# A change to a kernel

A Trainium2 kernel in raw Bass. Each change is traced through the code before it is run; then its result is given, and at the end why.

## The inputs

From the reference program:

~~~python
D_MODEL = 1024
BATCH = 1
SEQ = 512
DEPTH = 1
MEM_LEN = 256
HG_HEADS = 4
HG_KEY_DIM = 128
HG_VAL_DIM = 128
HG_KW = HG_HEADS * HG_KEY_DIM
HG_VW = HG_HEADS * HG_VAL_DIM
HG_CHUNK = 64
ATT_Q_HEADS = 8
ATT_KV_HEADS = 2
ATT_GROUP = ATT_Q_HEADS // ATT_KV_HEADS
ATT_HEAD_DIM = 64
ATT_QW = ATT_Q_HEADS * ATT_HEAD_DIM
ATT_KVW = ATT_KV_HEADS * ATT_HEAD_DIM
WINDOW = 128
ATT_BLOCK = 128
ROPE_THETA = 500000.0
ROT_DIM = ATT_HEAD_DIM // 4
MEM_HEADS = 4
MEM_HEAD_DIM = D_MODEL // MEM_HEADS
D_FF = 2816
CONV_WIDTH = 3
NORM_EPS = 1e-6
IN_SPLITS = (HG_KW, HG_KW, HG_KW, HG_VW, HG_VW, ATT_QW, ATT_KVW, ATT_KVW, D_MODEL, D_MODEL)
IN_COLS = sum(IN_SPLITS)
SPLIT_IDX = [int(c) for c in np.cumsum(IN_SPLITS)[:-1]]
CHUNK = 64
Q_BLOCK = 128
EPS = 1e-6
MLA_HEADS = 8
MLA_NOPE = 64
MLA_ROPE = 32
MLA_V = 64
MLA_Q_RANK = 384
MLA_KV_RANK = 256
ROPE_BASE = 10000.0
MLA_WIDTH = MLA_HEADS * MLA_V
DSA_HEADS = 8
DSA_HEAD_DIM = 64
DSA_WIDTH = DSA_HEADS * DSA_HEAD_DIM
def setup_inputs(seed=0):
    out = dict(first_inputs(seed))
    for name, value in second_inputs(seed + 1).items():
        if name != "x":
            out[name + "_2"] = value
    return out
def setup_inputs(seed=0):
    import zlib
    import numpy as np
    out = dict(_drawn_inputs(seed))
    spreads = {}
    factors = {'norm_mix': 4.625,
     'lower_bounds': 3.299,
     'hg_norm': 6.87,
     'attn_sink': 8.0,
     'norm_mem': 8.0,
     'norm_mem_kv': 8.0,
     'norm_ffn': 3.68,
     'conv_b': 8.0,
     'final_norm': 2.766,
     'norm_g_2': 4.432,
     'g_q_lat_2': 8.0,
     'g_kv_lat_2': 8.0}
    for name, (base, spread) in spreads.items():
        noise = np.random.default_rng([zlib.crc32(name.encode()), seed]).standard_normal(out[name].shape)
        drawn = base * np.exp(spread * noise) if base else spread * noise
        out[name] = __import__('jax').numpy.asarray(drawn.astype(out[name].dtype))
    for name, factor in factors.items():
        out[name] = (out[name] * factor).astype(out[name].dtype)
    return out
~~~

## The kernel

This version passes the check below. Parts that the changes do not touch are left out, as marked.

~~~python
from contextlib import ExitStack
import numpy as np
import concourse.bass as bass
from concourse import mybir
F32, F32R, I32 = mybir.dt.float32, mybir.dt.float32r, mybir.dt.int32
ACT = mybir.ActivationFunctionType
ALU = mybir.AluOpType
AX = mybir.AxisListType
P = 128
S = 512
ST = S // P
D = 1024
DC = D // P
# ... lines 14 to 21 left out
HALF = P // 2
# ... lines 23 to 29 left out
RUN = 32
# ... lines 31 to 33 left out
FF = 2816
FC = FF // P
# ... lines 36 to 40 left out
REL_BUCKETS = 32
REL_MAX = 128
TOEP = 640
# ... lines 44 to 56 left out
STREAM = [
# ... lines 58 to 66 left out
    ("a_mix", MIX), ("b_mix", MIX), ("out2", [1] * DC),
# ... lines 68 to 78 left out
    at, n = {}, 0
    for name, count in table:
        at[name] = n
        n += count
    return at, n
def q_turn(c):
    return FIRST["q_turn"] + c if c < 2 else FIRST["q_turn2"] + c - 2
def g_r(c):
    return FIRST["g_rest"] + c - 1 if c else FIRST["g_first"]
# ... lines 88 to 93 stand in the diff
ADDED, _ = running([(n, CHUNKS[n] - 1) for n in NORMS])
TURNED, _ = running([(f"head{h}", 1) for h in range(HG_HEADS)] + [("v_a", 1)] + [(f"mem{h}", 2) for h in range(MEM_HEADS)]
                    + [("v_b", 4)])
SILU, _ = running([("q_r", 4), ("g_r", 4), ("z_a", 4), ("z_b", 4)])
HALF_DONE, _ = running([("rec_mix", DC // 2), ("att_mix", DC // 2), ("uq", 3), ("ukv_k", 3), ("ukv_v", 3),
                        ("a_mix", DC // 2), ("b_mix", DC // 2)])
# ... lines 100 to 104 left out
KINDS = {
    "window": dict(heads=[0, 4, 1, 5, 2, 6, 3, 7], keys=band, per_round=8, banks=1, out="att", group=2),
    "memory": dict(heads=list(range(MEM_HEADS)), keys=lambda i: (0, 2), per_round=4, banks=2, out="mem_out", group=1),
# ... lines 108 to 110 left out
KINDS["window"]["serves"] = [(1, slice(0, S)), (0, slice(0, 2 * P)), (2, slice(P, S)), (3, slice(2 * P, S))]
KINDS["memory"]["serves"] = [(0, slice(0, S)), (1, slice(0, S))]
for _n in ("mla", "dsa"):
    KINDS[_n]["serves"] = [(t, slice(P * t, S)) for t in range(ST)]
# ... lines 115 to 158 left out
def build(nc, stream, xT, memT, pos, vecs, ident_d, const_r, const_a, const_d, sink_d, relb_d, gvec, x1_d, out_d):
    with ExitStack() as ctx:
        def sem(name):
            return ctx.enter_context(nc.semaphore(name))
        top = [1152]
# ... lines 164 to 167 left out
        def place(name, shape, dt=F32, at=None):
            size = 4 * int(np.prod(shape[1:]))
            off = aligned(size) if at is None else at
            assert off + size <= 229344, (name, off + size)
            if at is None:
                top[0] = off + size
            return nc.alloc_sbuf_tensor_at(name, shape, dt, offset=off)
        hT0 = top[0]
        hT = place("hT", [P, DC, S])
# ... lines 177 to 189 left out
        std = place("std", [P, S])
        rstd0 = aligned()
        rstd = place("rstd", [P, S])
        nt0 = aligned()
        nt = place("nt", [P, 2, S])
# ... lines 195 to 234 left out
        top[0] = gla0
# ... lines 236 to 239 left out
        wx0 = top[0]
# ... lines 241 to 250 left out
        mtA = place("mtA", [P, DC, S], at=qa0 - 4 * 12 * S)
        sgA = place("sgA", [P, 4, S], at=qa0 - 4 * 4 * S)
        mgH = place("mgH", [P, DC, S], F32R, at=qa0)
        mgL = place("mgL", [P, DC, S], F32R, at=wx0)
        top[0] = OVER
# ... lines 256 to 262 stand in the diff
        moH = place("moH", [P, DC, S], F32R)
        moL = place("moL", [P, DC, S], F32R)
        mx = place("mx", [P, 4, S])
        mPT = place("mPT", [P, 2, 2, S])
        nomask = place("nomask", [P, MEM])
        assert top[0] <= wx0 + 4 * DC * S
        top[0] = OVER
        aH = place("aH", [P, FC, S], F32R)
        aL = place("aL", [P, FC, S], F32R)
# ... lines 272 to 279 left out
        sums2 = place("sums2", [P, S], at=1775 * 128)
        top[0] = OVER
# ... lines 282 to 284 left out
        gv = place("gv", [8, TOEP])
        relb = place("relb", [REL_BUCKETS, 8])
# ... lines 287 to 294 left out
        d0 = top[0]
        top[0] = late0
        qlat = place("qlat", [P, 3, S])
# ... lines 298 to 302 left out
        qi = place("qi", [P, 2, S], at=d0 + 4 * (4 + 2 + 4 + 2 + 4 + 4 + 6) * S)
        assert top[0] <= d0
        top[0] = d0
# ... lines 306 to 311 left out
        b0 = top[0]
# ... lines 313 to 315 left out
        top[0] = b0
# ... lines 317 to 319 left out
        zb = place("zb", [P, 4, S], at=hT0 + 16 * S)
        top[0] = d0
        toep = place("toep", [P, 4, S])
        ybH = place("ybH", [P, 4, S], F32R)
        ybL = place("ybL", [P, 4, S], F32R)
# ... lines 325 to 331 stand in the diff
        ga = place("ga", [P, DC, S], at=nH0)
        yo = place("yo", [P, ST, D], at=nH0 + 4 * DC * S)
        pair = [ctx.enter_context(nc.psum_tensor(f"pair{i}", [P, 2 * S], F32)) for i in range(4)]
# ... lines 335 to 341 stand in the diff
        def u_low(c):
            return uL[:, c, :] if c < 5 else uLx[:, c - 5, :]
        def c_a(name, a, b):
            return cA[:, AT_A[name] + a:AT_A[name] + b]
        def c_r(name, a=0, b=P):
            return cR[:, AT_R[name] + a:AT_R[name] + b]
        def c_d(name, a, b):
            return cD[:, AT_D[name] + a:AT_D[name] + b]
        landed = [sem(f"landed{i}") for i in range(RAW)]
        high_done = sem("high_done")
        split_done = sem("split_done")
        multiplied = sem("multiplied")
        freed = [sem("freed0"), sem("freed1")]
# ... lines 355 to 360 stand in the diff
        ld_x = [sem(f"ld_input{i}") for i in range(DC // 2)]
        half_done = sem("half_done")
        ld_r, st_x1, ld_x1 = sem("ld_r"), sem("st_x1"), sem("ld_x1")
        dve_own = sem("dve_own")
        sq_made, sq_added, sum_done, std_made, r_made = (
            sem(n) for n in ("sq_made", "sq_added", "sum_done", "std_made", "r_made"))
        v_turned = sem("v_turned")
        nt_made, nh_made, nl_made = sem("nt_made"), sem("nh_made"), sem("nl_made")
        sg_made = sem("sg_made")
        x1_made, gained, y_turned = sem("x1_made"), sem("gained"), sem("y_turned")
        y_left, y_right = sem("y_left"), sem("y_right")
        rot_done, rot_used, rotated = sem("rot_done"), sem("rot_used"), sem("rotated")
        ld_id, mix_diag, mix_wide = sem("ld_id"), sem("mix_diag"), sem("mix_wide")
        f_made, lf_made, lf_turned, lh_made, lft_made, zero_one = (
            sem(n) for n in ("f_made", "lf_made", "lf_turned", "lh_made", "lft_made", "zero_one"))
        dec_done, exp_done, x_made, k_made = (sem(n) for n in ("dec_done", "exp_done", "x_made", "k_made"))
        rep_done, rep_out, kpz_made = sem("rep_done"), sem("rep_out"), sem("kpz_made")
        sc_done, masked, s_made = sem("sc_done"), sem("masked"), sem("s_made")
        cross_done, cross_out, o_done, o_out = (sem(n) for n in ("cross_done", "cross_out", "o_done", "o_out"))
        o_sq, o_sum, o_std, o_diag, o_wide = (sem(n) for n in ("o_sq", "o_sum", "o_std", "o_diag", "o_wide"))
        conv_made, fsg_made = sem("conv_made"), sem("fsg_made")
        a_sc, a_max, a_neg, a_exp, a_prob, a_turn, a_pt, a_pv = (
            sem("a_" + n) for n in ("sc", "max", "neg", "exp", "prob", "turn", "pt", "pv"))
        t_sc, t_relu, t_acc = sem("t_sc"), sem("t_relu"), sem("t_acc")
        gv_done, gv_out = sem("gv_done"), sem("gv_out")
        gains_made, eps_set, uh_made, ul_made = (sem(n) for n in ("gains_made", "eps_set", "uh_made", "ul_made"))
# ... lines 387 to 390 left out
        def _(sp):
            for c in range(0, DC, 2):
                sp.dma_start(hT[:, c:c + 2, :], xT[:, c:c + 2, :]).then_inc(ld_x[c // 2], 16)
# ... lines 394 to 411 left out
        def _(pool):
# ... lines 413 to 415 left out
            def split(r, turn_, n, used, high, low):
# ... lines 417 to 419 left out
                pool.tensor_tensor(tick[:, 1:2], tick[:, 0:1], tick[:, 0:1], ALU.add).then_inc(high_done, 1)
                pool.tensor_scalar(high, ring[:, r, :], 1.0, 0.0, ALU.mult, ALU.add).then_inc(high_done, 1)
# ... lines 422 to 433 left out
        def _(pe):
            mm = nc.tensor.matmul
# ... lines 436 to 442 left out
            def norm_sum(name, width=S):
                pe.wait_ge(sq_added, ADDED[name] + CHUNKS[name] - 1)
                if NORMS.index(name):
                    pe.wait_ge(std_made, NORMS.index(name))
                mm(bank(7)[:, :width], ones[:, :], sums[:, :width], start=True, stop=True).then_inc(sum_done, 1)
# ... lines 448 to 465 left out
            def project_two(stage, xs, inputs):
                g = FIRST[stage]
                outs, slots = [open_bank(g), open_bank(g + 1)], []
                for k, x in enumerate(xs):
                    pe.wait_ge(nl_made, SPLIT[inputs] + k + 1)
# ... lines 471 to 478 left out
            def project(stage, c0, n, xs, width=S, inputs=None):
                for c in range(c0, c0 + n):
                    out = open_bank(FIRST[stage] + c)[:, :width]
                    for k, x in enumerate(xs):
# ... lines 483 to 486 left out
                        elif inputs is not None and c == c0:
                            pe.wait_ge(nl_made, SPLIT[inputs] + k + 1)
# ... lines 489 to 517 left out
            def rotate(name, n, src, raw, perm, at=None, to=None):
# ... lines 519 to 526 left out
                mm(out, perm, src, start=True, stop=True).then_inc(rot_done, 1)
# ... lines 528 to 546 left out
            def token_scales(heads):
                for h in heads:
                    pe.wait_ge(o_diag, h + 1)
                    mm(bank((5, 6, 7, 4)[h]), ones[:, :], kk[:, 1, h, :], start=True, stop=True).then_inc(o_wide, 1)
            def recurrence(beside):
# ... lines 552 to 579 left out
                def tile_decays(h, i):
# ... lines 581 to 584 left out
                    for d, name in enumerate(("Df", "Db")):
                        for x, low in ((lftH, False), (lftL, True)):
                            for g in range(2):
                                rows = slice(HALF * g, HALF * g + HALF)
# ... lines 589 to 591 left out
                def tile_scores(h, i):
# ... lines 593 to 605 left out
                    mm(pair[3][:, P * LEVELS:], kfb[:, cs], qT[:, h, cs], start=True, stop=True).then_inc(sc_done, 1)
# ... lines 607 to 638 left out
                for n in range(2):
                    pe.wait_ge(spreads, n + 1)
                    mm(bank(6 + n), c_a("pick", 0, P), wide[:, n, :], start=True, stop=True).then_inc(widened, 1)
# ... lines 642 to 678 left out
            def attention(name, terms, value, probs, turned, beside=lambda s: None, tail=lambda n: None):
# ... lines 680 to 707 left out
                def weigh(js):
# ... lines 709 to 711 left out
                    if ST * js[0] % per == 0 and rnd >= ahead:
                        pe.wait_ge(nt_made, k0 + banks * (rnd - ahead + 1))
                    for bk in range(banks):
                        out = bank(6 + (rnd % 2 if banks == 1 else bk))
                        for n_t, (t, qs) in enumerate(kind["serves"]):
                            for j in js:
                                w, rows = value(kind["heads"][j], t, bk)
# ... lines 719 to 806 left out
            def window_terms(h, i, keys):
                rows = slice(64 * (h // 4), 64 * (h // 4) + 64)
                return [(qa[rows, h % 4, P * i:P * i + P], ka[rows, keys])]
            def window_value(h, t, bk):
                rows = slice(64 * (h // 4), 64 * (h // 4) + 64)
                return va[:, t, rows], rows
            def rec_beside(s):
                if s == 0:
                    pe.wait_ge(nl_made, SPLIT["rec"] + 4)
# ... lines 816 to 834 left out
            pe.wait_ge(nl_made, SPLIT["memory"] + DC)
# ... lines 836 to 844 left out
            def mem_terms(h, i, keys):
                if i == 0:
                    for j in (6, 7):
                        out_of_bank(pe, FIRST[f"mem{h}"] + j)
                return [(mq[:, 2 * h + b, P * i:P * i + P], mk[:, 2 * h + b, :]) for b in range(2)]
            def mem_value(h, t, bk):
                return mv[:, t, 256 * h + P * bk:256 * h + P * bk + P], slice(0, P)
            attention("memory", mem_terms, mem_value, mx, mPT, mem_beside)
            project("mem_o", 0, DC, parts(moH, moL, DC), inputs="mem_out")
            project("up", 0, 1, n_parts, inputs="ffn")
            norm_sum("ffn")
            project("up", 1, 2 * FC - 1, n_parts)
            project("down", 0, DC, parts(aH, aL, FC), inputs="hidden")
            u_parts = [(uH[:, k, :], u_low(k)) for k in range(DC)]
            project("q_lat", 0, 1, u_parts, inputs="unscaled")
            pe.wait_ge(sq_added, ADDED["mix2"] + CHUNKS["mix2"] - 1)
            pe.wait_ge(eps_set, 1)
            norm_sum("final")
            mm(bank(6), ones[:, :], sums2[:, :], start=True, stop=False)
# ... lines 864 to 882 stand in the diff
            last.then_inc(rep_done, 1)
            mm(bank(2), c_d("rep_k", 0, P), pk[:, :], start=True, stop=True).then_inc(rep_done, 1)
            mm(bank(3), c_d("rep_r", 0, P), pk[:, :], start=True, stop=True).then_inc(rep_done, 1)
            rotate("second", 0, pk[:, :], FIRST["small"], c_d("rep_p", 0, P), to=6)
            def index_scores(n):
# ... lines 888 to 890 left out
                    pe.wait_ge(t_acc, 4 * n)
                else:
                    pe.wait_ge(rep_out, 3)
                for g in range(4):
                    rows = slice(32 * g, 32 * g + 32)
# ... lines 896 to 903 stand in the diff
            ql, ck = parts(qlH, qlL, 3), parts(ckH, ckL, 2)
            pe.wait_ge(nl_made, SPLIT["q_lat"] + 3)
            halves("uq", lambda s: 2 * s, 3, 3, ql, lambda s: index_scores(3 + s))
            pe.wait_ge(nl_made, SPLIT["c_kv"] + 2)
# ... lines 908 to 914 left out
            for c in range(2):
                rotate("second", 1 + c, qp[:, c, :], FIRST["uq"] + 4 + c, c_d("perm", 0, P))
# ... lines 917 to 937 left out
            def mla_terms(h, i, keys):
                qs = slice(P * i, P * i + P)
                rows = head_rows(h)
# ... lines 941 to 968 left out
            pe.wait_ge(std_made, NORMS.index("out"))
# ... lines 970 to 980 left out
            for i in (2, 3):
                if i == 3:
                    pe.wait_ge(std_made, NORMS.index("out") + 1)
# ... lines 984 to 987 left out
        def _(act):
# ... lines 989 to 1002 left out
            def copy_out(stage, c, dst, cols=None, scale=1.0):
                b, free = product(stage, c)
                A(dst, b if cols is None else cols(b), ACT.Copy, scale=scale).then_inc(free, 1)
            def squares(name, x, ready, width=S, chunks=None):
                for c in range(CHUNKS[name]) if chunks is None else chunks:
# ... lines 1008 to 1014 left out
                    A(sq[:, a % 2, :width] if c else sums[:, :width], x[:, c, :], ACT.Square).then_inc(sq_made, 1)
            def deviation(name, width=S):
                i = NORMS.index(name)
                act.wait_ge(sum_done, i + 1)
                if i:
                    act.wait_ge(r_made, i)
                A(std[:, :width], bank(7)[:, :width], ACT.Sqrt, scale=1.0 / (P * CHUNKS[name]), bias=EPS).then_inc(std_made, 1)
# ... lines 1022 to 1035 left out
            def high(name, c, dst, width=S):
                k = SPLIT[name] + c
                act.wait_ge(nt_made, k + 1)
                A(dst, split_at(k, width), ACT.Copy).then_inc(nh_made, 1)
# ... lines 1040 to 1049 left out
            def head_out(h, j):
                stage = f"head{h}"
                if j < 2:
                    b, free = product(stage, j)
                    A(kk[:, j, h, :], b, ACT.Sigmoid).then_inc(free, 1)
# ... lines 1055 to 1063 left out
            def recurrence(beside):
# ... lines 1065 to 1068 left out
                def logs_high(h):
                    act.wait_ge(lf_turned, h + 1)
                    A(lftH[:, :, :, :].rearrange("p d t k -> p (d t k)"), pair[1][:, :], ACT.Copy).then_inc(lh_made, 1)
# ... lines 1072 to 1100 left out
                A(sinA[:, :], bank(6), ACT.Copy).then_inc(tables, 1)
# ... lines 1102 to 1105 left out
                for h in range(HG_HEADS):
# ... lines 1107 to 1129 left out
                    A(qT[:, h, :], bank(2), ACT.Copy).then_inc(o_out, 1)
# ... lines 1131 to 1133 left out
            def attention(name, probs, turned, dst, sink=False, beside=lambda s: None, tail=lambda n: None):
# ... lines 1135 to 1147 left out
                def turned_probs(x):
# ... lines 1149 to 1153 left out
                    A(turned[:, j % 2, a:b, P * i:P * i + P],
                      bank(4 + u % 2)[:, :P * (b - a)].rearrange("p (t q) -> p t q", q=P), ACT.Copy).then_inc(a_pt, 1)
# ... lines 1156 to 1171 left out
            def mix_out(stage, k, sg, before=None):
                if k % 4 < 2:
# ... lines 1174 to 1179 left out
                    bk, free = product(stage, k)
                    A(sg[:, c % ring, :], bk, ACT.Sigmoid).then_inc(free, 1)
            def merge(stage, sg, dst, name, before, beside=lambda p: None):
                for k in range(16):
                    mix_out(stage, k, sg, before)
                    if k % 4 == 1:
                        beside(k // 4)
                    if k % 4 == 1 and k >= 4:
                        for c in (k // 2 - 2, k // 2 - 1):
                            high(name, c, dst[:, c, :])
                for c in (DC - 2, DC - 1):
                    high(name, c, dst[:, c, :])
# ... lines 1192 to 1197 left out
            squares("mix", hT, lambda c: act.wait_ge(ld_x[c // 2], 16), chunks=range(4))
            act.wait_ge(lb_diff, 1)
            A(lbs[:, 16:32], lbs[:, 16:32], ACT.Exp).then_inc(lb_exp, 1)
            squares("mix", hT, lambda c: act.wait_ge(ld_x[c // 2], 16), chunks=range(4, DC))
            A(warm[:, 0:1], ones[:, 0:1], ACT.Sqrt)
            act.wait_ge(sum_done, 1)
            A(ocol[:, :ST], bank(7)[:, :ST], ACT.Sqrt, scale=1.0 / D, bias=EPS).then_inc(std_made, 1)
# ... lines 1205 to 1236 left out
            attention("window", wx, wPT, attH, sink=True,
                      beside=lambda s: [mix_out("rec_mix", k, sgA) for k in mix_done(s)])
            barrier()
            act.dma_start(memx[:, :, :], memT).then_inc(ld_mem, 16)
            merge("att_mix", sgA, mgH, "merged", "rec_mix",
                  lambda p: squares("memory", memx, lambda c: act.wait_ge(ld_mem, 16), MEM, (2 * p, 2 * p + 1)))
# ... lines 1243 to 1274 left out
            for j in range(FC):
# ... lines 1276 to 1279 left out
                if j >= 1:
                    high("hidden", j - 1, aH[:, j - 1, :])
            high("hidden", FC - 1, aH[:, FC - 1, :])
            act.wait_ge(gains_made, 1)
            for c in range(DC):
                out_of_bank(act, FIRST["down"] + c)
                A(uH[:, c, :], hT[:, c, :], ACT.Copy, scale=g12[:, c:c + 1]).then_inc(uh_made, 1)
                for n, total in ((0, sums), (1, sums2)):
                    a = ADDED["final"] + 2 * (c - 1) + n
                    if c:
                        act.wait_ge(sq_added, a - 1)
                    if c == DC - 1 and n == 0:
                        i = NORMS.index("final")
                        A(warm[:, i:i + 1], ones[:, 0:1], ACT.Sqrt)
                    A(sq[:, a % 2, :] if c else total[:, :], hT[:, c, :], ACT.Square,
                      scale=vcol("final_norm", c) if n else 1.0).then_inc(sq_made, 1)
            act.dma_start(cD[:, :], const_d).then_inc(ld_d, 16)
            act.dma_start(relb[:, :], relb_d).then_inc(ld_d, 16)
# ... lines 1298 to 1310 stand in the diff
            copy_out("q_idx", 1, qi[:, 1, :])
            highs("q_lat", qlH, 3)
            copy_out("small", 0, pk[:, :])
            deviation("c_kv")
            highs("c_kv", ckH, 2)
            sigmoids("z_a", [0])
            act.wait_ge(rep_done, 1)
            A(wtok[:, :, :], bank(4).rearrange("p (t k) -> p t k", k=P)[:, :, 64:64 + IDX_HEADS], ACT.Copy,
              scale=IDXW_SCALE).then_inc(rep_out, 1)
# ... lines 1320 to 1327 stand in the diff
                for half in range(2):
# ... lines 1329 to 1336 stand in the diff
            for s in range(3):
# ... lines 1338 to 1349 stand in the diff
                    copy_out(stage, j, (qb if stage == "q_b" else kb)[:, j, :])
                elif stage == "v_b":
                    value_out(stage, j, vB)
                else:
                    sigmoids(stage, [j])
            for item in DSA_ITEMS[:2]:
                dsa_copy(*item)
            attention("mla", dx, dPT, yaH, beside=lambda s: [dsa_copy(*item) for item in dsa_done(s)],
# ... lines 1358 to 1360 left out
            def load_bias(h, done):
                act.dma_start(toep[:, h % 4, :], bass.AP(gvec.tensor, h * P * TOEP + P - 1, [[TOEP - 1, P], [1, S]])).then_inc(done, 16)
            for h in range(4):
                load_bias(h, ld_toep)
            mix_out("a_mix", 0, sgD)
            mix_out("a_mix", 1, sgD)
            def dsa_beside(s):
# ... lines 1368 to 1370 left out
                for k in mix_done(s):
                    mix_out("a_mix", k, sgD)
            attention("dsa", dx, dPT, ybH, beside=dsa_beside)
            barrier()
            act.dma_start(hT[:, :, :], x1_d).then_inc(ld_x1, 16)
            merge("b_mix", sgD, mg2H, "merged2", "a_mix")
            squares("out", hT, residual("out2"))
            act.wait_ge(sum_done, NORMS.index("out") + 1)
            A(ycol[:, :], bank(0)[:, :ST], ACT.Sqrt, scale=1.0 / D, bias=EPS).then_inc(std_made, 1)
            act.wait_ge(r_made, NORMS.index("out") + 1)
            for i in range(ST):
                act.wait_ge(y_turned, i + 1)
                A(yo[:, i, S:], bank(OUT_BANK[i][1]), ACT.Copy, scale=ycol[:, i:i + 1]).then_inc(y_right, 1)
        @block.vector
        def _(dve):
# ... lines 1386 to 1399 left out
            def open_split(name, c, width=S):
                k = SPLIT[name] + c
                if k >= 2:
                    dve.wait_ge(nl_made, k - 1)
                return split_at(k, width)
            def low(name, c, hi, lo, width=S):
                k = SPLIT[name] + c
                dve.wait_ge(nh_made, k + 1)
                V.tensor_tensor(lo[:, c, :], split_at(k, width), hi[:, c, :].bitcast(F32),
                                ALU.subtract).then_inc(nl_made, 1)
            def accumulate(name, c, width=S):
                a = ADDED[name] + c - 1
                dve.wait_ge(sq_made, SQUARE[name] + c + 1)
                if a:
                    dve.wait_ge(sq_added, a)
                V.tensor_tensor(sums[:, :width], sums[:, :width], sq[:, a % 2, :width], ALU.add).then_inc(sq_added, 1)
# ... lines 1416 to 1434 stand in the diff
            def silu(stage, chunks, dst, scale=None):
                for c in chunks:
                    dve.wait_ge(sg_made, SILU[stage] + c + 1)
                    b, free = product(stage, c)
                    sg = sgb[:, (SILU[stage] + c) % 2, :]
                    if scale is None:
                        V.tensor_tensor(dst[:, c, :], b, sg, ALU.mult).then_inc(free, 1)
                    else:
                        V.scalar_tensor_tensor(out=dst[:, c, :], in0=b, scalar=scale, in1=sg,
                                               op0=ALU.mult, op1=ALU.mult).then_inc(free, 1)
            def rotate(name, n, x, cos, sin, at=None, to=None):
# ... lines 1446 to 1455 left out
                V.tensor_tensor(x, x, part, ALU.add).then_inc(rotated, 1)
            def residual(stage, name, chunks=range(DC), after=lambda c: None):
                for c in chunks:
                    b, free = product(stage, c)
                    V.tensor_tensor(hT[:, c, :], b, hT[:, c, :], ALU.add).then_inc(free, 1)
# ... lines 1461 to 1483 left out
            def recurrence():
# ... lines 1485 to 1489 left out
                def keys(h):
# ... lines 1491 to 1494 left out
                    V.tensor_tensor(kfb[:, :], kk[:, 0, h, :], kk[:, 1, h, :], ALU.add).then_inc(k_made, 1)
# ... lines 1496 to 1541 left out
                def select(h, i):
# ... lines 1543 to 1552 left out
                    V.tensor_reduce(Sg[:, i, P * i:P * i + P], lev[:, :, :].rearrange("p l t -> p t l"),
                                    AX.X, ALU.add).then_inc(s_made, 1)
# ... lines 1555 to 1559 left out
                def queries(h):
                    dve.wait_ge(sg_made, SILU["q_r"] + h + 1)
                    b, free = product(f"head{h}", 2)
                    V.scalar_tensor_tensor(out=qT[:, h, :], in0=b, scalar=HG_SCALE, in1=sgb[:, h % 2, :],
                                           op0=ALU.mult, op1=ALU.mult).then_inc(free, 1)
# ... lines 1565 to 1624 left out
            def normed_output(h):
                out = open_split("rec", h)
                dve.wait_ge(o_wide, h + 1)
                V.tensor_tensor(out, qT[:, h, :], bank((5, 6, 7, 4)[h]), ALU.mult).then_inc(nt_made, 1)
                if h:
                    low("rec", h - 1, recH, recL)
            def rotary_angles():
# ... lines 1632 to 1639 left out
                src = ang[:, None, :].broadcast_to([P, 2, RUN])
                for piece in (PI_A, PI_B, PI_C):
                    own(V.scalar_tensor_tensor(out=rest[:, :, :], in0=turn[:, :, :], scalar=-piece, in1=src,
                                               op0=ALU.mult, op1=ALU.add))
                    src = rest[:, :, :]
# ... lines 1645 to 1654 left out
            def cosines():
                dve.wait_ge(widened, 2)
                V.tensor_scalar(cosA[:, :], bank(7), vcol("still", 0), None, ALU.add).then_inc(tables, 1)
            def attention(name, x_buf, scale, mask, hi, lo, bias=None, sink=False, gate=None,
                          beside=lambda s: None, tail=lambda n: None):
# ... lines 1660 to 1663 left out
                def row_max(x):
# ... lines 1665 to 1670 left out
                    sx, src, by = x_buf[:, u % 4, :w], bank(2 + u % 2)[:, :w], scale
                    if bias is not None:
                        own(V.scalar_tensor_tensor(out=sx, in0=src, scalar=scale, in1=bias(h, i),
                                                   op0=ALU.mult, op1=ALU.add))
                        src, by = sx, 1.0
# ... lines 1676 to 1694 left out
                for s in range(steps + out_lag + 3):
# ... lines 1696 to 1705 left out
                    if 0 <= y < n and y % per == per - 1:
                        rnd = y // per
                        for bk in range(banks):
                            c = rnd * banks + bk
                            out = open_split(kind["out"], c)
                            dve.wait_ge(a_pv, kind["first_head"] + (y + 1) // ST)
                            src = bank(6 + (rnd % 2 if banks == 1 else bk))
                            if gate is None:
                                V.tensor_copy(out, src).then_inc(nt_made, 1)
                            else:
                                V.tensor_tensor(out, src, gate[:, c, :], ALU.mult).then_inc(nt_made, 1)
                    y = group * (s - out_lag - 2) + group - 1
                    if 0 <= y < n and y % per == per - 1:
                        for bk in range(banks):
                            low(kind["out"], (y // per) * banks + bk, hi, lo)
            def mix_branch(stage, c, sg, use):
# ... lines 1722 to 1724 left out
                if c % 2:
                    dve.wait_ge(multiplied, ENDS[g])
                else:
                    dve.wait_ge(half_done, HALF_DONE[stage] + p + 1)
                use(c, bank(g % 2), sg[:, c % sg.shape[1], :], freed[g % 2])
# ... lines 1730 to 1741 stand in the diff
                    beside(p)
                    for c in (2 * p, 2 * p + 1):
                        mix_branch(stage, c, sg, use)
                low(name, DC - 1, hi, lo)
            dve.wait_ge(ld_vec, 16)
            bound_differences()
            accumulate_all("mix")
            lower_bounds()
            dve.wait_ge(std_made, 1)
            V.reciprocal(ocol[:, :ST], ocol[:, :ST]).then_inc(r_made, 1)
            dve.wait_ge(r_made, 1)
            dve.wait_ge(ld_id, 16)
            for i in range(ST):
                last = V.tensor_scalar(rstd[:, P * i:P * i + P], ident[:, :], ocol[:, i:i + 1], None, ALU.mult)
            last.then_inc(mix_diag, 1)
            dve.wait_ge(mix_wide, 1)
            for c in range(DC):
                V.scalar_tensor_tensor(out=open_split("mix", c), in0=hT[:, c, :], scalar=vcol("norm_mix", c), in1=bank(6),
                                       op0=ALU.mult, op1=ALU.mult).then_inc(nt_made, 1)
                if c:
                    low("mix", c - 1, nH, nL)
            low("mix", DC - 1, nH, nL)
# ... lines 1764 to 1780 left out
            attention("window", wx, ATT_SCALE, band_mask, attH, attL, sink=True,
                      beside=lambda s: [first_branch("rec_mix", c, sgA, mtA) for c in branches_done(s)],
                      tail=lambda n: first_branch("rec_mix", 6 + n, sgA, mtA))
            barrier()
            def add_memory(p):
# ... lines 1786 to 1792 stand in the diff
                    out = open_split(name, c)
                    out_of_bank(dve, FIRST[stage] + c)
                    V.tensor_scalar(out, hT[:, c, :], vcol(gain, c), None, ALU.mult).then_inc(nt_made, 1)
                    if c:
                        low(name, c - 1, nH, nL)
                return use
            norm("memory", memx, "norm_mem_kv", mnH, mnL, MEM,
                 lambda c: residual("mix_out", "mem", [c // 2 - 2]) if c in (4, 6) else None)
            scale_queries = with_gain("mix_out", "mem", "norm_mem")
            for c in range(2):
                scale_queries(c)
            residual("mix_out", "mem", range(2, DC), scale_queries)
            low("mem", DC - 1, nH, nL)
            own(V.memset(nomask[:, :], 0.0))
            def mem_query(h, b):
                bk, free = product(f"mem{h}", 4 + 2 * b)
                V.tensor_tensor(mq[:, 2 * h + b, :], bk, rstd[:, :], ALU.mult).then_inc(free, 1)
            inverse("mem")
# ... lines 1811 to 1818 left out
            V.tensor_tensor(g12[:, :], vec[:, VEC["final_norm"]:VEC["final_norm"] + DC],
                            vec[:, VEC["norm_g_2"]:VEC["norm_g_2"] + DC], ALU.mult).then_inc(gains_made, 1)
# ... lines 1821 to 1824 left out
            for j in range(FC):
                w = [vcol("conv_w", 3 * j + t) for t in range(3)]
                x, y = gpad[:, j % 2, :], cv[:, j % 2, :]
                b, free = product("up", 2 * j)
                V.tensor_tensor(x[:, 1:S + 1], b, rstd[:, :], ALU.mult).then_inc(free, 1)
# ... lines 1830 to 1832 left out
                V.scalar_tensor_tensor(out=y, in0=x[:, 2:S + 2], scalar=w[2], in1=y,
                                       op0=ALU.mult, op1=ALU.add).then_inc(conv_made, 1)
# ... lines 1835 to 1837 left out
                out = open_split("hidden", j)
                b, free = product("up", 2 * j + 1)
                V.tensor_tensor(fu[:, j % 2, :], b, sgb[:, j % 2, :], ALU.mult).then_inc(free, 1)
                out_of_bank(dve, FIRST["up"] + 2 * j + 1)
                V.tensor_tensor(out, fu[:, j % 2, :], x[:, 1:S + 1], ALU.mult).then_inc(nt_made, 1)
                if j:
                    low("hidden", j - 1, aH, aL)
            low("hidden", FC - 1, aH, aL)
            V.memset(eps[:, :], EPS).then_inc(eps_set, 1)
            def add_squares(c):
                for n, total in ((0, sums), (1, sums2)):
                    a = ADDED["final"] + 2 * (c - 1) + n
                    dve.wait_ge(sq_made, SQUARE["final"] + 2 * c + n + 1)
                    dve.wait_ge(sq_added, a)
                    V.tensor_tensor(total[:, :], total[:, :], sq[:, a % 2, :], ALU.add).then_inc(sq_added, 1)
            for c in range(DC):
                if c >= 2:
                    add_squares(c - 1)
                b, free = product("down", c)
                V.tensor_tensor(hT[:, c, :], b, hT[:, c, :], ALU.add).then_inc(free, 1)
                dve.wait_ge(uh_made, c + 1)
                V.scalar_tensor_tensor(out=u_low(c), in0=hT[:, c, :], scalar=g12[:, c:c + 1], in1=uH[:, c, :].bitcast(F32),
# ... lines 1860 to 1887 stand in the diff
            inverse("c_kv")
            norm("c_kv", ckv, "g_kv_lat_2", ckH, ckL)
            silu("z_a", [0], za)
            dve.wait_ge(ld_d, 32)
            dve.wait_ge(rep_out, 3)
            rotate("second", 0, kp[:, :], c_d("cos", 0, S), c_d("sin", 0, S), to=6)
            dve.wait_ge(rotated, ROTATE["second"] + 1)
            for g in range(2):
                V.tensor_scalar(kpz[:, g, :], kp[:, :], c_d("parity", g, g + 1), None, ALU.mult).then_inc(kpz_made, 1)
# ... lines 1897 to 1904 left out
            def index_sum(n):
# ... lines 1906 to 1908 left out
                for k in range(4):
                    h, done = 4 * h4 + k, 4 * n + k
                    dve.wait_ge(t_relu, 2 * n + k // 2 + 1)
                    if h:
                        dve.wait_ge(t_acc, done)
# ... lines 1914 to 1924 stand in the diff
                    top_keys(1, r)
                index_sum(n)
            for r in range(6, 10):
                top_keys(1, r)
            for c in range(2):
                rotate("second", 1 + c, qp[:, c, :], c_d("cos", 0, S), c_d("sin", 0, S))
# ... lines 1931 to 1934 left out
            def causal_mask(i):
                return c_d("causal", S - P * (i + 1), S)
# ... lines 1937 to 1944 left out
            attention("mla", dx, MLA_SCALE, causal_mask, yaH, yaL, gate=za, beside=mla_beside,
# ... lines 1946 to 1953 left out
                if h >= 4 and i == 0:
                    dve.wait_ge(ld_late[h - 4], 16)
                return toep[:, h % 4, S - P * (i + 1):]
            attention("dsa", dx, ATT_SCALE, top_mask, ybH, ybL, gate=zb, bias=head_bias,
# ... lines 1958 to 1964 stand in the diff
                V.tensor_tensor(hT[:, c, :], b, hT[:, c, :], ALU.add).then_inc(free, 1)
                out_of_bank(dve, FIRST["out2"] + c)
                V.tensor_scalar(ga[:, c, :], hT[:, c, :], vcol("final_g_2", c), None, ALU.mult).then_inc(gained, 1)
                if 1 <= c < DC - 1:
                    accumulate("out", c)
            dve.wait_ge(std_made, NORMS.index("out") + 1)
            V.reciprocal(ycol[:, :], ycol[:, :]).then_inc(r_made, 1)
            dve.wait_ge(r_made, NORMS.index("out") + 1)
# ... lines 1973 to 1975 left out
def level_constants():
# ... lines 1977 to 1979 left out
    for l in range(LEVELS):
        c = 1 << l
        for b in range(HALF // c):
# ... lines 1983 to 1991 left out
            lo, hi = slice(mid - c, mid), slice(mid, mid + c)
# ... lines 1993 to 2020 left out
def constants_d():
# ... lines 2022 to 2033 left out
    onehot = np.zeros((P, TOEP), np.float32)
    onehot[bucket, np.arange(TOEP)] = 1.0
# ... lines 2036 to 2049 left out
def weight_stream(a):
# ... lines 2051 to 2069 left out
    q_lat, c_kv, k_rope, z_a, q_b, k_b, v_b, z_b, q_idx, k_idx, w_idx, gate_a2, gate_b2 = np.split(w2, cuts, 1)
# ... lines 2071 to 2111 left out
    named.update(conv_w=conv, lower=lower, inv_freq=inv, still=still)
# ... lines 2113 to 2116 left out
def kernel(**inputs):
# ... lines 2118 to 2131 left out
    x1_d = nc.dram_tensor("x1_d", (P, DC, S), F32).ap()
# ... lines 2133 to 2136 left out
~~~

## The check

Each version is built for the chip and then run in the instruction-level simulator with its race detector on. The run must end, and the outputs must be finite and agree with the reference within bounds. A version can fail by a data race, a semaphore race, a deadlock, NaN or inf, wrong values, a read of memory that it has not written, or a refusal by the build. The simulator fills memory that was never written with NaN and refuses most reads of bytes that still belong to an earlier tile.

## Change 1, to the kernel above

~~~diff
--- before.py
+++ after.py
@@ -88,6 +88,8 @@
 SPLIT, _ = running([("mix", DC), ("rec", 4), ("att", 4), ("merged", DC), ("memory", DC), ("mem", DC),
                     ("mem_out", DC), ("ffn", DC), ("hidden", FC), ("mix2", DC), ("q_lat", 3),
                     ("c_kv", 2), ("y_a", 4), ("y_b", 4), ("merged2", DC)])
+IN_BANKS = {SPLIT[n] + c for n in ("mix", "merged", "memory", "mem", "ffn", "hidden", "mix2", "q_lat", "c_kv", "merged2")
+            for c in range({"hidden": FC, "q_lat": 3, "c_kv": 2}.get(n, DC))}
 NORMS = ["mix", "memory", "mem", "ffn", "final", "mix2", "q_lat", "c_kv", "out"]
 CHUNKS = {n: {"q_lat": 3, "c_kv": 2}.get(n, DC) for n in NORMS}
 SQUARE, _ = running([(n, CHUNKS[n]) for n in NORMS])
@@ -256,7 +258,7 @@
         memx = place("memx", [P, DC, MEM])
         mnH = place("mnH", [P, DC, MEM], F32R)
         mnL = place("mnL", [P, DC, MEM], F32R, at=wx0 + 4 * DC * S)
-        addA = place("addA", [P, 2, S])
+        top[0] += 4 * 2 * S
         mk = place("mk", [P, DC, MEM])
         mv = place("mv", [P, 2, D])
         mq = place("mq", [P, DC, S])
@@ -325,7 +327,6 @@
         mtD = place("mtD", [P, DC, S])
         sgD = place("sgD", [P, 2, S], at=rl0)
         assert top[0] <= b0
-        addD = place("addD", [P, 2, S], at=d0)
         mg2L = place("mg2L", [P, DC, S], F32R, at=b0)
         mg2H = place("mg2H", [P, DC, S], F32R, at=late0 + 4 * 8 * S)
         OUT_BANK = [(2, 3), (4, 5), (6, 1), (7, 0)]
@@ -335,7 +336,7 @@
         def bank(b):
             return pair[b // 2][:, S * (b % 2):S * (b % 2) + S]
         def split_at(k, width=S):
-            return (bank(4 + k % 2) if k < DC else nt[:, k % 2, :])[:, :width]
+            return (bank(4 + k % 2) if k in IN_BANKS else nt[:, k % 2, :])[:, :width]
         def vcol(name, c):
             i = VEC[name] + c
             return vec[:, i:i + 1]
@@ -355,6 +356,7 @@
         phase = sem("phase")
         ld_vec, ld_a, ld_pos, ld_mem, ld_d, ld_toep, st_gvec, st_out = (
             sem(n) for n in ("ld_vec", "ld_a", "ld_pos", "ld_mem", "ld_d", "ld_toep", "st_gvec", "st_out"))
+        scale_out = sem("scale_out")
         ones_set, borders, angles, waves, spreads, widened, tables, lb_diff, lb_exp = (
             sem(n) for n in ("ones_set", "borders", "angles", "waves", "spreads", "widened", "tables", "lb_diff", "lb_exp"))
         ld_late = [sem(f"ld_late{h}") for h in range(4)]
@@ -864,19 +866,18 @@
             mm(bank(6), eps[:, :], sums[:, :], start=False, stop=True).then_inc(sum_done, 1)
             project("q_lat", 1, 2, u_parts)
             project("c_kv", 0, 2, u_parts)
-            pe.wait_ge(ld_d, 32)
-            rows = slice(0, REL_BUCKETS)
-            mm(bank(4)[0:8, :], relb[:, :], c_d("onehot", 0, S)[rows, :], start=True, stop=True)
-            mm(bank(5)[0:8, :TOEP - S], relb[:, :], c_d("onehot", S, TOEP)[rows, :], start=True, stop=True).then_inc(gv_done, 1)
+            def relative_bias(a, b):
+                rows = slice(0, REL_BUCKETS)
+                mm(bank(7)[0:8, :b - a], relb[:, :], c_d("onehot", a, b)[rows, :], start=True, stop=True).then_inc(gv_done, 1)
             project("q_idx", 0, 1, n_parts, inputs="mix2")
+            norm_sum("q_lat")
             project("q_idx", 1, 1, n_parts)
-            norm_sum("q_lat")
+            norm_sum("c_kv")
             project("small", 0, 1, n_parts)
-            norm_sum("c_kv")
             project("z_a", 0, 1, n_parts)
             out_of_bank(pe, FIRST["small"])
-            pe.wait_ge(gv_out, 2)
-            pe.wait_ge(std_made, NORMS.index("final") + 1)
+            pe.wait_ge(nl_made, SPLIT["c_kv"] + 2)
+            pe.wait_ge(ld_d, 32)
             for i in range(ST):
                 cs = slice(P * i, P * i + P)
                 last = nc.tensor.transpose(bank(4)[:, cs], pk[:, cs], ident[:, :])
@@ -896,8 +897,12 @@
                     last = mm(bank(2 + g)[:, :w], qi[rows, h4, P * i:P * i + P], ki[rows, :w], start=True, stop=True)
                 last.then_inc(t_sc, 1)
             project("z_a", 1, 1, n_parts)
+            pe.wait_ge(std_made, NORMS.index("c_kv") + 1)
+            relative_bias(0, S)
             index_scores(0)
             project("z_a", 2, 1, n_parts)
+            pe.wait_ge(gv_out, 1)
+            relative_bias(S, TOEP)
             index_scores(1)
             project("z_a", 3, 1, n_parts)
             index_scores(2)
@@ -1298,13 +1303,10 @@
             act.wait_ge(sum_done, NORMS.index("mix2") + 1)
             A(std[:, :], bank(6), ACT.Sqrt, scale=1.0 / D, bias=EPS * EPS).then_inc(std_made, 1)
             act.wait_ge(r_made, NORMS.index("final") + 1)
+            A(sums2[:, :], bank(2), ACT.Copy).then_inc(scale_out, 1)
             A(std[:, :], bank(7), ACT.Sqrt, scale=1.0 / D, bias=EPS).then_inc(std_made, 1)
             highs("mix2", nH, DC)
             squares("q_lat", qlat, lambda c: out_of_bank(act, FIRST["q_lat"] + c))
-            act.wait_ge(gv_done, 1)
-            A(gv[:, :S], bank(4)[0:8, :], ACT.Copy).then_inc(gv_out, 1)
-            A(gv[:, S:], bank(5)[0:8, :TOEP - S], ACT.Copy).then_inc(gv_out, 1)
-            act.wait_ge(gv_out, 2)
             copy_out("q_idx", 0, qi[:, 0, :])
             deviation("q_lat")
             squares("c_kv", ckv, lambda c: out_of_bank(act, FIRST["c_kv"] + c))
@@ -1320,8 +1322,6 @@
             for n, (b, dst) in enumerate(((2, ki), (3, kp))):
                 act.wait_ge(rep_done, 2 + n)
                 A(dst[:, :], bank(b), ACT.Copy).then_inc(rep_out, 1)
-            act.wait_ge(x1_made, DC)
-            act.dma_start(x1_d, hT[:, :, :]).then_inc(st_x1, 16)
             def index_relu(n):
                 w = P * (n // 2 + 2)
                 act.wait_ge(t_sc, n + 1)
@@ -1329,8 +1329,12 @@
                     two = pair[1 + half][:, :].rearrange("p (b t) -> p b t", b=2)[:, :, :w]
                     A(two, two, ACT.Relu, scale=IDX_SCALE).then_inc(t_relu, 1)
             sigmoids("z_a", [1])
+            act.wait_ge(gv_done, 1)
+            A(gv[:, :S], bank(7)[0:8, :], ACT.Copy).then_inc(gv_out, 1)
             index_relu(0)
             sigmoids("z_a", [2])
+            act.wait_ge(gv_done, 2)
+            A(gv[:, S:], bank(7)[0:8, :TOEP - S], ACT.Copy).then_inc(gv_out, 1)
             index_relu(1)
             sigmoids("z_a", [3])
             index_relu(2)
@@ -1338,12 +1342,15 @@
                 for c in (2 * s, 2 * s + 1):
                     copy_out("uq", c, qn[:, c, :] if c < 4 else qp[:, c - 4, :])
                 index_relu(3 + s)
+            act.wait_ge(x1_made, DC)
+            act.dma_start(x1_d, hT[:, :, :]).then_inc(st_x1, 16)
             for c in range(4):
                 copy_out("ukv_k", c, kn[:, c, :])
             for i in range(ST):
                 copy_out("ukv_v", i, vA[:, i, :])
             barrier()
             act.wait_ge(st_x1, 16)
+            act.wait_ge(gv_out, 2)
             act.dma_start(gvec, gv[:, None, :].broadcast_to([8, P, TOEP])).then_inc(st_gvec, 16)
             def dsa_copy(stage, j):
                 if stage in ("q_b", "k_b"):
@@ -1416,19 +1423,21 @@
             def accumulate_all(name, width=S):
                 for c in range(1, CHUNKS[name]):
                     accumulate(name, c, width)
+            def scale_of(name):
+                return {"memory": bank(2), "q_lat": bank(3), "c_kv": bank(2)}.get(name, rstd)
             def inverse(name, width=S):
                 i = NORMS.index(name)
                 dve.wait_ge(std_made, i + 1)
-                V.reciprocal(rstd[:, :width], std[:, :width]).then_inc(r_made, 1)
+                V.reciprocal(scale_of(name)[:, :width], std[:, :width]).then_inc(r_made, 1)
                 dve.wait_ge(r_made, i + 1)
-            def normed(out, x, gain, c, width=S):
-                return V.scalar_tensor_tensor(out=out, in0=x[:, c, :], scalar=vcol(gain, c), in1=rstd[:, :width],
+            def normed(name, out, x, gain, c, width=S):
+                return V.scalar_tensor_tensor(out=out, in0=x[:, c, :], scalar=vcol(gain, c), in1=scale_of(name)[:, :width],
                                               op0=ALU.mult, op1=ALU.mult)
             def norm(name, x, gain, hi, lo, width=S, beside=lambda c: None):
                 chunks = CHUNKS[name]
                 for c in range(chunks):
                     beside(c)
-                    normed(open_split(name, c, width), x, gain, c, width).then_inc(nt_made, 1)
+                    normed(name, open_split(name, c, width), x, gain, c, width).then_inc(nt_made, 1)
                     if c:
                         low(name, c - 1, hi, lo, width)
                 low(name, chunks - 1, hi, lo, width)
@@ -1730,12 +1739,12 @@
             def first_branch(stage, c, sg, mt):
                 mix_branch(stage, c, sg, lambda c, src, g, free:
                            V.tensor_tensor(mt[:, c, :], src, g, ALU.mult).then_inc(free, 1))
-            def merge(stage, sg, mt, add, name, hi, lo, beside=lambda p: None):
+            def merge(stage, sg, mt, name, hi, lo, beside=lambda p: None):
                 def use(c, src, g, free):
                     out = open_split(name, c)
-                    V.tensor_tensor(add[:, c % 2, :], src, g, ALU.mult).then_inc(free, 1)
+                    V.tensor_tensor(bank(2 + c % 2), src, g, ALU.mult).then_inc(free, 1)
                     out_of_bank(dve, FIRST[stage] + 4 * (c // 2) + 2 + c % 2)
-                    V.tensor_tensor(out, add[:, c % 2, :], mt[:, c, :], ALU.add).then_inc(nt_made, 1)
+                    V.tensor_tensor(out, bank(2 + c % 2), mt[:, c, :], ALU.add).then_inc(nt_made, 1)
                     if c:
                         low(name, c - 1, hi, lo)
                 for p in range(DC // 2):
@@ -1786,7 +1795,7 @@
                 for c in (2 * p, 2 * p + 1):
                     if c:
                         accumulate("memory", c, MEM)
-            merge("att_mix", sgA, mtA, addA, "merged", mgH, mgL, add_memory)
+            merge("att_mix", sgA, mtA, "merged", mgH, mgL, add_memory)
             inverse("memory", MEM)
             def with_gain(stage, name, gain):
                 def use(c):
@@ -1860,28 +1869,25 @@
                                        op0=ALU.mult, op1=ALU.subtract).then_inc(ul_made, 1)
             add_squares(DC - 1)
             dve.wait_ge(std_made, NORMS.index("final") + 1)
-            V.reciprocal(sums2[:, :], std[:, :]).then_inc(r_made, 1)
+            V.reciprocal(bank(2), std[:, :]).then_inc(r_made, 1)
             dve.wait_ge(r_made, NORMS.index("final") + 1)
             def scaled(stage, c, dst):
                 b, free = product(stage, c)
                 V.tensor_tensor(dst[:, c, :], b, sums2[:, :], ALU.mult).then_inc(free, 1)
-            scaled("q_lat", 0, qlat)
             for c in range(DC):
                 V.scalar_tensor_tensor(out=open_split("mix2", c), in0=hT[:, c, :], scalar=g12[:, c:c + 1],
-                                       in1=sums2[:, :], op0=ALU.mult, op1=ALU.mult).then_inc(nt_made, 1)
+                                       in1=bank(2), op0=ALU.mult, op1=ALU.mult).then_inc(nt_made, 1)
                 if c:
                     low("mix2", c - 1, nH, nL)
-                if c in (1, 4):
-                    scaled("q_lat", 1 + c // 4, qlat)
+                if c == 1:
+                    dve.wait_ge(scale_out, 1)
+                if c in (1, 3, 5):
+                    scaled("q_lat", c // 2, qlat)
             low("mix2", DC - 1, nH, nL)
             for c in range(2):
                 scaled("c_kv", c, ckv)
             accumulate_all("q_lat")
             inverse("mix2")
-            for c in range(DC):
-                V.scalar_tensor_tensor(out=hT[:, c, :], in0=hT[:, c, :], scalar=vcol("final_norm", c), in1=rstd[:, :],
-                                       op0=ALU.mult, op1=ALU.mult).then_inc(x1_made, 1)
-            dve.wait_ge(x1_made, DC)
             inverse("q_lat")
             accumulate_all("c_kv")
             norm("q_lat", qlat, "g_q_lat_2", qlH, qlL)
@@ -1914,11 +1920,18 @@
                     V.scalar_tensor_tensor(out=acc, in0=bank(2 + k)[:, :w], scalar=wtok[:, i, h:h + 1],
                                            in1=acc if h else c_d("causal", S - w, S),
                                            op0=ALU.mult, op1=ALU.add).then_inc(t_acc, 1)
+            def final_normed(chunks):
+                for c in chunks:
+                    V.scalar_tensor_tensor(out=hT[:, c, :], in0=hT[:, c, :], scalar=vcol("final_norm", c), in1=rstd[:, :],
+                                           op0=ALU.mult, op1=ALU.mult).then_inc(x1_made, 1)
             index_sum(0)
+            final_normed(range(0, 3))
             silu("z_a", [2], za)
             index_sum(1)
+            final_normed(range(3, 6))
             silu("z_a", [3], za)
             index_sum(2)
+            final_normed(range(6, DC))
             dve.wait_ge(t_acc, 8)
             for n in (3, 4, 5):
                 for r in (2 * n - 6, 2 * n - 5):
@@ -1958,7 +1971,7 @@
                       beside=lambda s: [first_branch("a_mix", c, sgD, mtD) for c in branches_done(s)],
                       tail=lambda n: first_branch("a_mix", 6 + n, sgD, mtD))
             barrier()
-            merge("b_mix", sgD, mtD, addD, "merged2", mg2H, mg2L)
+            merge("b_mix", sgD, mtD, "merged2", mg2H, mg2L)
             dve.wait_ge(ld_x1, 16)
             for c in range(DC):
                 b, free = product("out2", c)
~~~

### Trace

1. Hunks in order.
- `IN_BANKS` names split indices; `split_at` sends them to banks 4/5 instead of `nt`.
- `addA` becomes a skip of the same `4 * 2 * S` bytes; `addD` goes.
- New semaphore `scale_out`.
- PE: the bias product moves from banks 4/5 to bank 7, in two parts. `norm_sum` of q_lat and c_kv move earlier. The waits before the transposes change.
- ACT: copies bank 2 to `sums2`; the gv copies and the x1 store move later.
- DVE: `scale_of` uses banks 2/3; merge adds in bank `2 + c % 2`; the final reciprocal goes to bank 2; x1 is normalised between the index sums.

2. Split ring. `open_split` waits `nl_made >= k - 1`, so split k-2 has had its low part made. For mix2, c=0 and c=1 alternate parity, and c=7 waits for c=5. ACT's `high` reads bank `4 + k % 2` after `nt_made`, and `low` reads it after `nh_made`. DVE's next write is to the other bank. No bank has two engines at once here. Moving between `nt` and banks keeps the same wait.

3. Does PE use banks 4/5 during these stages? Attention turns probabilities there. The mem queries need the whole `mem` split first, and scores and turns follow them. For ffn, the first write follows `out_of_bank` of mem_o 0, whose product needs every mem_out low. The att_mix and b_mix merges follow `barrier()`. The final output banks take `ga`, made after out2, and out2 needs all of merged2. No overlap on the printed lines.

4. Operand rules. Merge's first op reads bank `g % 2` and SBUF `g`, writing bank 2/3. Its second reads bank 2/3 and `mt`, writing bank 4/5. `normed` reads SBUF `x`, a pointer scalar and one bank. `low` reads one bank and SBUF `hi`. Each has one PSUM tensor input, the most the Trainium skill's PSUM page allows VectorE, and the PSUM writes are fp32. Legal.

5. Merge read-after-write: the add follows `out_of_bank(dve, ...)`, which waits for the `free` increment of the op that wrote bank `2 + c % 2`. c=0 uses bank 2, c=1 bank 3, c=7 bank 3. Then `inverse("memory", MEM)` writes bank 2 and waits `r_made` before `normed`. Closed.

6. Final scale. DVE writes bank 2 with `r_made` and waits for it. ACT waits the same value and copies bank 2 to `sums2`. PE read `sums2` in the bank 6 sum; ACT has already waited `sum_done` for mix2, so that read is over. After the copy, DVE reads `sums2` only in `scaled`, first at c=1 after `dve.wait_ge(scale_out, 1)`. The bytes are ordered.

7. But is bank 2 touched by two engines together? After `r_made`, DVE's c=0 op reads bank 2 while ACT's copy reads it, and nothing orders the two. The Trainium skill's PSUM page says reads against reads from two engines on one bank and quadrant collide on silicon. The values are unchanged and there is no write in the pair, so no result depends on their order. As a memory race between a write and another access it is none. Whether the simulator's detector counts two reads as a bank conflict is not shown by the code; this stays the main doubt.

8. Later writes of bank 2: `inverse("c_kv")` comes after DVE's own `scale_out` wait. The q_lat scale is in bank 3, read only by DVE. PE's rep products into banks 2, 3 and the transpose into bank 4 wait `nl_made >= SPLIT["c_kv"] + 2`, which follows every `normed` and `low`. That wait also covers the dropped `final` std wait for bank 6, since c_kv's std comes later. The dropped `gv_out` wait has no bank left to guard.

9. Could this loop deadlock? DVE at c=1 runs `low(0)`, needing `nh_made` from ACT; ACT posts `scale_out` and the bank 7 std first, both needing only `r_made`. q_lat 2 needs q_lat 0's bank, freed at c=1; c_kv 0 needs q_lat 1, freed at c=3; c_kv 1 needs q_lat 2, freed at c=5. ACT's q_lat squares follow the highs. PE q_idx 0, then q_lat's sum, then q_idx 1; ACT copies q_idx 0 before `deviation("q_lat")`. c_kv's sum needs its squares and accumulates, which follow q_lat's std and inverse. ACT's `copy_out("small")` needs PE to reach small, and PE gets there after c_kv's sum, whose squares ACT makes earlier. PE's later `nl_made` wait needs ACT's c_kv highs, and small has been issued. No cycle.

10. Bank 7. `norm_sum("q_lat")` waits `std_made >= 6`, reached once ACT has read bank 7 for mix2. The c_kv sum waits 7. `relative_bias(0, S)` waits 8. The second part waits `gv_out >= 1`, so ACT has read the first. Widths are 512 and 128, inside a bank. ACT waits `gv_done` 1, then 2, one increment per product. Its first wait follows `sigmoids("z_a", [1])`, projected before that bias product. The gvec store waits `gv_out >= 2`. Attention's bank 7 use is later than `index_relu(1)`, which follows the second copy.

11. x1. `final_normed` increments 3 + 3 + 2 = 8 = DC. ACT waits 8 after the uq copies; DVE needs only `index_relu(2)`, which ACT has done by then. `zb` aliases hT but is filled in later stages, after `st_x1` is waited behind the barrier. `rstd` must keep mix2's inverse until index sum 2; q_lat and c_kv now write banks 3 and 2, so no printed line overwrites it. Placements that may use `rstd0` are left out and are not guessed at.

12. `sums` and `std`. ACT's q_lat std waits `r_made >= 6`, after DVE's mix2 reciprocal. c_kv's std waits 7. `sums` is rewritten for c_kv only after `sum_done` of q_lat. Closed. `relb` is read later than before, behind `ld_d >= 32`.

13. Weighing. All written bytes are ordered and every wait is reachable. The riskiest new access is bank 2 in the final scale: `dve.wait_ge(scale_out, 1)` orders its `sums2` use and the later rewrite, leaving only the read beside a read. If that is reported, the fault would be a bank conflict. The forecast is a pass, with that doubt.

Verdict before the run: it passes the check (chance of passing: 66 in 100).

### Result

The version failed with a data race.

~~~text
PsumBankConflict: PSUM bank conflict (core 0): DVE READ(pair1) and the earlier Activation READ(pair1) both use PSUM bank 2, partitions 0-31, and nothing orders them: the earlier instruction is Activation instruction #467 and engine DVE is only synchronized with Activation instructions through #466.
Prior Instruction I-8806 : ACT Activation wait:S[r_made]>=5 out=[dt.float32@sums2_135_set:[[512, 128], [1, 512]]] in=[dt.float32@pair1_set:[[1024, 128], [1, 512]], 0, 1, 0] func=ActivationFunctionType.Copy  update:S[scale_out]++1
Current Instruction I-11577 : DVE TensorScalarPtr wait:S[nl_made]>=77 out=[dt.float32@pair2_set:[[1024, 128], [1, 512]]] in=[dt.float32@hT_49_set:[[4096, 128], [1, 512]], dt.float32@g12_72_set:[[8, 128], [1, 1]], dt.float32@pair1_set:[[1024, 128], [1, 512]]] op0=AluOpType.mult reverse0=False op1=AluOpType.mult reverse1=False apply_transpose=False is_tensor_scalar_addr=False is_scalar_tensor_tensor=True is_tensor_tensor_scan=False negate_second_output=False  update:S[nt_made]++1
~~~

## Trying a fix

Step 7 found this fault: ACT instruction I-8806, the copy of bank 2 into `sums2`, and DVE instruction I-11577, the c=0 `mix2` op (`nl_made>=77`), both read `pair1` unordered. `dve.wait_ge(scale_out, 1)` comes only at c=1; it must precede the loop, ahead of the first bank 2 read.

~~~diff
--- before.py
+++ after.py
@@ -1872,4 +1872,5 @@
             V.reciprocal(bank(2), std[:, :]).then_inc(r_made, 1)
             dve.wait_ge(r_made, NORMS.index("final") + 1)
+            dve.wait_ge(scale_out, 1)
             def scaled(stage, c, dst):
                 b, free = product(stage, c)
@@ -1880,6 +1881,4 @@
                 if c:
                     low("mix2", c - 1, nH, nL)
-                if c == 1:
-                    dve.wait_ge(scale_out, 1)
                 if c in (1, 3, 5):
                     scaled("q_lat", c // 2, qlat)
~~~

The completed copy now precedes every DVE read of bank 2 in the `mix2` loop, and still precedes `scaled` and the later reciprocal into bank 2. ACT needs only `r_made`, already incremented by DVE, before it posts `scale_out`, so the earlier wait closes no cycle. No count or space changes. The remaining risk is a later fault hidden by the first, in the moved bank 7 products or the x1 store; the printed waits appear to order both. Chance of passing: 85 in 100.

The patched version passed the check.

The run confirms that `dve.wait_ge(scale_out, 1)` before the loop removes the conflict; the patched version was not run on a chip. The patch cures the fault and gives up the overlap of the `sums2` copy with the c=0 and c=1 operations. A DVE copy of bank 2 into `sums2`, untested, would instead remove ACT's read.

## Why change 1 failed

The deciding rule is that two engines may not use one PSUM bank and quadrant unordered, two reads included. It is printed in the message and stated by the Trainium skill's PSUM page. Before the change the scale lay in `sums2`, in SBUF, outside that rule.

A chip would be harmed when the reads overlap, which is likely because one semaphore value releases both. That page reports `PSUM_COLLISION` and mostly wrong data for colliding reads.

The trace in hindsight. Step 7 found the exact pair and then dismissed it: "The values are unchanged and there is no write in the pair, so no result depends on their order." The rule it had just cited says the opposite: a read beside a read is a fault in PSUM. The step applied the SBUF idea of a race. The check's text does not name bank conflicts, but the result reports this one as a data race.

Comparing the place of the `scale_out` wait, after the c=1 multiply, with ACT's copy settles the matter from printed lines. Step 7 named only c=0; c=1 was exposed too. Step 13 repeated the error with "All written bytes are ordered", which is the wrong test for a bank that is only being read. Step 6's closing claim, "The bytes are ordered", is true of the bytes but does not test the use of the bank.

The trace named no second fault, and the patched version showed none in the check.

To carry over. When a change moves a shared operand from SBUF into PSUM, list every engine that reads or writes that bank and require that the accesses of any two of them to the same bank and quadrant are ordered, reads against reads included; check that the wait stands before the first access that it must order.
